# A change to a kernel

A Trainium2 kernel in raw Bass. Each change is traced through the code before it is run; then its result is given, and at the end why.

## The inputs

From the reference program:

~~~python
D_MODEL = 1024
BATCH = 1
SEQ = 256
DEPTH = 2
CHUNK = 64
EPS = 1e-6
ROPE_BASE = 10000.0
RET_HEADS = 4
RET_DIM = 128
RET_VDIM = 128
ATT_HEADS = 8
ATT_DIM = 64
ATT_LEFT_CHUNKS = 8
REL_CLIP = 128
REL_SIZE = CHUNK - 1 + REL_CLIP + 1
SB_HEADS = 16
SB_DIM = 64
SB_BLOCK = 128
N_EXPERTS = 16
N_GROUPS = 4
TOP_K = 2
D_EXPERT = 512
N_EVEN = (DEPTH + 1) // 2
N_ODD = DEPTH // 2
RET_W = RET_HEADS * RET_DIM
RET_VW = RET_HEADS * RET_VDIM
ATT_W = ATT_HEADS * ATT_DIM
EVEN_IN = 2 * RET_W + 2 * RET_VW + 3 * ATT_W
EVEN_MIX = RET_VW + ATT_W
EVEN_SPLITS = (RET_W, 2 * RET_W, 2 * RET_W + RET_VW, 2 * RET_W + 2 * RET_VW,
               2 * RET_W + 2 * RET_VW + ATT_W, 2 * RET_W + 2 * RET_VW + 2 * ATT_W)
SB_W = SB_HEADS * SB_DIM
ODD_IN = 3 * SB_W
HEAD_DIM = 64
ROPE_DIM = HEAD_DIM // 4
ROPE_THETA = 500000.0
Q_BLOCK = 128
FOX_HEADS = D_MODEL // (2 * HEAD_DIM)
NSA_HEADS = D_MODEL // (2 * HEAD_DIM)
NSA_KV_GROUPS = 2
NSA_HPG = NSA_HEADS // NSA_KV_GROUPS
def setup_inputs(seed=0):
    out = dict(first_inputs(seed))
    for name, value in second_inputs(seed + 1).items():
        if name != "x":
            out[name + "_2"] = value
    return out
def setup_inputs(seed=0):
    import zlib
    import numpy as np
    out = dict(_drawn_inputs(seed))
    spreads = {}
    factors = {'att_q_norm_g': 8.0,
     'att_k_norm_g': 3.837,
     'ev_cmp_pos_k_2': 29.431,
     'ev_cmp_pos_v_2': 4.089,
     'od_lambda_2': 8.0,
     'od_subln_g_2': 64.0,
     'att_rel_bias': 3.241}
    for name, (base, spread) in spreads.items():
        noise = np.random.default_rng([zlib.crc32(name.encode()), seed]).standard_normal(out[name].shape)
        drawn = base * np.exp(spread * noise) if base else spread * noise
        out[name] = __import__('jax').numpy.asarray(drawn.astype(out[name].dtype))
    for name, factor in factors.items():
        out[name] = (out[name] * factor).astype(out[name].dtype)
    return out
~~~

## The kernel

This version passes the check below. Parts that the changes do not touch are left out, as marked.

~~~python
import concourse.bass as bass
from concourse import mybir
from contextlib import ExitStack
import numpy as np
F32 = mybir.dt.float32
F32R = mybir.dt.float32r
I32 = mybir.dt.int32
ALU = mybir.AluOpType
ACT = mybir.ActivationFunctionType
AX = mybir.AxisListType
S, D = 256, 1024
TB = S // 128
KD = D // 128
CHUNK = 64
RET_HEADS, RET_DIM = 4, 128
ATT_HEADS = 8
HD = 64
EXPERTS, GROUPS, PER_GROUP, D_EXP = 16, 4, 4, 512
D_FF = 2816
EVEN_IN, ODD_IN, EV_IN, OD_IN = 3584, 3072, 2848, 3072
MEM_HEADS, MEM_W = 4, 256
CMP_N = 15
SLOTS = 128
RING = 3
TILE = 2048
SPLITS = 3
NEG = -1.0e30
EPS = 1e-6
# ... lines 29 to 35 stand in the diff
EVEN_ORDER = [0, 1, 4, 5, 2, 6, 3]
PASS_TILES = 6 * PER_GROUP
NORMED = {"ev_in": 9, "od_in": 19}
EV_ORDER = [3, 4, 5, 0, 1, 2]
class Count:
    def __init__(self, sem, at=0):
        self.sem, self.at, self.n = sem, at, 0
    def up(self):
        self.n += 1
        return self.sem, 1
    def now(self):
        return self.sem, self.at + self.n
class Plan:
    def __init__(self):
        self.tiles, self.chunks, self.turns, self.splits = [], [], {}, []
        self.pe_tiles = self.halves = 0
        self.evac = {"act": 0, "dve": 0}
        self.loads = [0] * RING
        self.others = {"ada": 0, "mem": 0, "sum": 0}
        self.n_turns = 0
    def tile(self, user="pe", split=True):
        n = len(self.tiles)
        self.loads[n % RING] += 16
        t = dict(n=n, slot=n % RING, loaded=self.loads[n % RING], user=user, size=TILE)
        if user == "pe":
            t["order"] = self.pe_tiles
            self.pe_tiles += 1
            if split:
                t["split"] = len(self.splits)
                self.splits.append(n)
        else:
# ... lines 67 to 91 left out
def make_plan():
    p = Plan()
    st = {"ada": [], "mem": []}
# ... lines 95 to 100 left out
                then()
        st.setdefault(name, []).append((ts, [p.chunk(ts[1], tb == 1, evac) for tb in range(TB)]))
    def proj(name, cols, evac):
        for j in range(-(-cols // 512)):
            group(name, evac, min(512, cols - 512 * j))
    def ada(count):
        for _ in range(count):
            j = len(st["ada"])
            st["ada"].append(p.tiles_of(2, user="sum" if j in SUMMED else "ada"))
            if j + 1 == IN_SPLITS[0]:
                st["ada"] += [None] * len(IN_SPLITS)
                p.others["ada"] += 2 * len(IN_SPLITS)
    def mem():
        st["mem"].append(p.tile(user="mem"))
    def experts(l):
        st[f"moe{l}"] = p.tiles_of(PASSES * PASS_TILES)[0]
    def feed_forward(l):
        st[f"ffn{l}"] = p.tiles_of(3 * FFN_STEPS)[0]
        p.evac["dve"] += 4
    def cross(l):
        t = p.tile()
        st[f"caq{l}"] = (t, [p.chunk(t, i == 1, "act") for i in range(2)])
        t = p.tile()
        st[f"cao{l}"] = (t, [p.chunk(t, i == 3, "dve") for i in range(4)])
    ada(ADA_FIRST)
    for l in range(2):
        p.turn(f"mem{l}", KD)
    p.turn("a0h1", KD)
    for j in range(7):
        group("even_in", "act")
# ... lines 131 to 137 stand in the diff
    experts(0)
    p.turn("a1h1", KD)
    for j in range(6):
        group("odd_in", "act", then=mem if j == 1 else lambda: None)
        ada(1 <= j <= ADA_ODD)
    p.turn("a1qk", 16)
    ada(ADA_A1)
    proj("odd_out", D, "dve")
    (first, low_banks), (second, high_banks) = st["odd_out"]
    for x, y in zip(low_banks, high_banks):
        p.chunks[x], p.chunks[y] = {**p.chunks[y], "q": x}, {**p.chunks[x], "q": y}
    st["odd_out"] = [(first, high_banks), (second, low_banks)]
    p.turn("a1raw", 2)
    experts(1)
    def compress():
        st["cmp"] = p.tiles_of(2, split=False)
    for j in EV_ORDER:
        group("ev_in", "act", min(512, EV_IN - 512 * j), compress if j == EV_ORDER[-1] else lambda: None)
    (_, before_last), last_two = st["ev_in"][-2][0], st["ev_in"][-1][0]
    p.used_in_order([*st["cmp"], before_last, *last_two])
    p.turn("b0sparse", 8)
    p.turn("b0forget", 8)
    proj("ev_out", D, "dve")
    mem()
    cross(0)
    mem()
    feed_forward(0)
    proj("od_in", OD_IN, "act")
    p.turn("b1q", 8)
    p.turn("b1k", 8)
# ... lines 168 to 171 left out
    assert len(st["ada"]) == 24
    return p, st
def build(nc, a, out):
# ... lines 175 to 177 left out
    with ctx:
# ... lines 179 to 234 left out
        before = CS[:, 128:256]
        strict = CS[:, 128:512]
        upto = CS[:, 512:640]
        after = CS[:, 640:768]
# ... lines 239 to 260 left out
        PS = ctx.enter_context(nc.psum_tensor("banks", [128, 8, 512], F32))
# ... lines 262 to 279 left out
        mod_ready = sem("mod_in_psum")
        mod_taken = sem("mod_taken")
# ... lines 282 to 359 left out
        FHH, FHL = PARTS[:, 4096:4608], PARTS[:, 4608:5120]
        END_HIGH, END_LOW = SCRR[:, 0:512], SCRR[:, 512:1024]
        def y_high(y, h):
            if isinstance(y, int) and y == PASSES:
                return OVER_YH[:, 512 * h:512 * (h + 1)]
            return YH[:, bass.ds(y * D + h * 512, 512)]
        def y_low(y, h):
            if isinstance(y, int) and y == PASSES:
                return NH[h][:, 0:512]
            return YL[h][:, bass.ds(y * 512, 512)]
        def scatter_bank(l, c):
            return 4 + (c + 2 * l) % 4
        def slot(n):
            return W[:, n % RING, :]
        def cols(w, lo, n, k0=0, k=KD):
            return w.rearrange("(k p) n -> p k n", p=128)[:, k0:k0 + k, lo:lo + n]
        def high(s):
            return HI[:, s % SPLITS, :]
        def low(s):
            return LO[:, s % SPLITS, :]
        def half_of(ap, i, size=TILE):
            return ap[:, i * size // 2:(i + 1) * size // 2]
        def pair(n, k):
            s = tiles[n]["split"]
            return [ap.rearrange("p (k n) -> p k n", k=k) for ap in (high(s), low(s))]
        HIGH_AHEAD, LOW_AHEAD = {"a0": (), "b0": ()}, {"a0": (), "b0": ()}
        PASS_ORDER = [("g", 0), ("u", 0), ("g", 1), ("u", 1), ("d", 0), ("g", 2), ("u", 2), ("d", 1),
                      ("g", 3), ("u", 3), ("d", 2), ("d", 3)]
        PLACE = {x: i for i, x in enumerate(PASS_ORDER)}
        STICKS = 8
# ... lines 390 to 395 stand in the diff
        def stick_logs_at(t):
            return AUX[:, 768 * (t % 2):768 * (t % 2 + 1)].rearrange("p (e n) -> p e n", e=2)
        def stick_probs_at(t):
            return AUX[:, 1536 + 768 * (t % 2):2304 + 768 * (t % 2)].rearrange("p (e n) -> p e n", e=2)
        W2K, W2V = W2[:, 0:128], W2[:, 128:192]
        TAIL = PR[:, TB * EV_IN:]
        CT, VC, VB = TAIL[:, 0:256], TAIL[:, 256:384], TAIL[:, 384:896]
        KC = TAIL[:, 1182:1246].rearrange("p (g c) -> p g c", g=2)
        KD4 = NB[:, :, 512:1024].rearrange("p t (x n) -> p t x n", x=4)
        XS = [NB[:, i, 0:512].rearrange("p (k n) -> p k n", k=16) for i in range(2)]
        XP = [NB[:, 1, 512 + 128 * i:640 + 128 * i] for i in range(2)]
        CP = NB[:, 0, 512:768].rearrange("p (t n) -> p t n", t=TB)
        PCT = TAIL[:, 926:1182]
        negsel = AUX[:, 0:1024].rearrange("p (h n) -> p h n", h=8)
        GT = ST[:, 264:312].rearrange("p (t n) -> p t n", t=TB)
        DIAG = PR[:, 6144:6400].rearrange("p (t n) -> p t n", t=TB)
        JUNK = [PR[:, 2048 + 512 * i:2560 + 512 * i] for i in range(4)]
        class Pairs:
            def __init__(self, name, P=None):
                self.name, self.wide = name, name[:2] == "ca"
                self.keys = [256, 256] if self.wide else [128, 256]
                self.width = sum(self.keys)
                self.first, self.first_out, count, self.out_banks = {
                    "a0": (0, 0, 4, [2, 3]), "b0": (4, 4, 12, [6, 7]), "ca0": (16, 12, 2, [6, 7]),
                    "ca1": (18, 14, 2, [6, 7])}[name]
                self.first_wide = {"ca0": 0, "ca1": 2}.get(name, 0)
                self.score_sets = 1 if name == "a0" else 2
                self.weight_sets = 2 if self.wide else 3
                self.deep = name != "a0"
                self.lag = 2 if self.deep else 1
# ... lines 426 to 506 left out
        def _(eng):
            def free(n, i):
                if n >= RING:
# ... lines 510 to 516 left out
                    else:
                        eng.wait_ge({"ada": ada_used, "mem": mem_used}[old["user"]], old["order"] + 1)
# ... lines 519 to 528 left out
            def ada(count=1):
                for _ in range(count):
                    j = loaded_chunks[0]
                    loaded_chunks[0] += 1
                    group(st["ada"][j], a["ada_w"][j // 12, j % 12])
# ... lines 534 to 580 left out
                                eng.wait_ge(ovf[l]["used"], n - RING + 1)
                            eng.dma_start(slot(n).rearrange("p (x n) -> p x n", x=2),
                                          whole(expert_source(l, kind, group, e, half)))\
                                .then_inc(ovf_loaded[l][n % RING], 16)
                    eng.wait_ge(ovf[l]["used"], PASS_TILES)
            def feed_forward(l):
                base = st[f"ffn{l}"]
                up, down = [a["ffn_wg_2"][l], a["ffn_wu_2"][l]], a["ffn_wd_2"][l]
                def source(i, s):
                    return up[i][s] if i < 2 else down[s - 1]
                for i in range(2):
                    load(base + i, source(i, 0))
                first_split = tiles[base]["split"]
                if tiles[base - 1]["user"] == "mem":
                    eng.wait_ge(mem_used, tiles[base - 1]["order"] + 1)
                with eng.Fori(0, (FFN_STEPS - 1) // 2) as it:
                    for j in range(6):
                        n = base + 2 + j
                        src = source(j % 3, it * 2 + 1 + j // 3)
                        for x in range(2):
                            eng.wait_ge(split_ready, 2 * (first_split + 2 + j - RING) + x + 1 + it * 12)
                            load_half(n, x, src)
                load(base + 3 * FFN_STEPS - 1, down[FFN_STEPS - 1])
            def cross(l):
                load(st[f"caq{l}"][0], a["ca_wq_2"][l])
                load(st[f"cao{l}"][0], a["ca_wo_2"][l])
            ada(ADA_FIRST)
            for j in range(7):
                group(st["even_in"][j][0], a["even_w_in"][EVEN_ORDER[j]])
                ada(ADA_EVEN.count(j))
            for n in range(len(IN_SPLITS)):
# ... lines 612 to 618 stand in the diff
            for j in range(6):
                if j == 1:
                    load(st["odd_in"][1][0][0], a["odd_w_in"][1, 0])
                    overflow(0)
                    mem()
                    eng.wait_ge(moe["scattered"], 1)
                    load(st["odd_in"][1][0][1], a["odd_w_in"][1, 1])
                else:
                    group(st["odd_in"][j][0], a["odd_w_in"][j])
                ada(1 <= j <= ADA_ODD)
            ada(ADA_A1)
            stream("odd_out", a["odd_w_out"])
            experts(1)
            for j, (ts, _) in enumerate(st["ev_in"]):
                w = a["ev_w_in_last"] if EV_ORDER[j] == EV_IN // 512 else a["ev_w_in_2"][EV_ORDER[j]]
                if j in (1, 5):
                    load(ts[0], w[0])
                    if j == 1:
                        overflow(1)
                    else:
                        for i, name in enumerate(("ev_cmp_w1_k_2", "ev_cmp_w1_v_2")):
                            load(st["cmp"][i], a[name])
                    load(ts[1], w[1])
                else:
                    group(ts, w)
            stream("ev_out", a["ev_w_out_2"])
            mem()
            cross(0)
            mem()
            feed_forward(0)
            stream("od_in", a["od_w_in_2"])
# ... lines 650 to 658 left out
        def _(eng):
# ... lines 660 to 780 left out
            def group(ts, qs, n, fresh, halfway=None, amid=None, by_half=False, done=0):
                for i, t in list(enumerate(ts))[done:]:
                    if i and halfway is not None:
                        halfway()
# ... lines 785 to 805 left out
            def project(name, width=lambda j: 512, between=lambda j: None, fresh=None, halfway=lambda j: None, state=None,
                        amid=lambda j, i: None, by_half=False, begun=False):
                for j, (ts, qs) in enumerate(st[name]):
                    if j == 0 and state is not None:
                        group_of_state(ts, qs, width(j), state)
                    else:
                        group(ts, qs, width(j), None if j else fresh, lambda: halfway(j), lambda i: amid(j, i),
                              by_half and j == 0, int(begun and j == 0))
                    between(j)
            def ada_part(j, i, bank):
# ... lines 816 to 820 left out
                else:
                    t = st["ada"][j][i]
# ... lines 823 to 829 left out
            def ada_parts(j, bank):
                for i in range(2):
                    ada_part(j, i, bank)
            def modulate(j, bank, after=0, at=0):
                acc, bank = ACC[j % 2], B[bank]
                if j in SUMMED:
                    column = ones[:, 0:1]
                    eng.wait_ge(ada_summed, 2 * (tiles[st["ada"][j][1]]["order"] + 1))
                else:
                    column = one_in_32
                    eng.wait_ge(ada_copied, STRIPS.index(j) + 1)
                if after:
                    eng.wait_ge(mod_taken, after)
                if (j % 12) // 2 in (2, 5):
                    mm = eng.matmul(bank[:, :], column.to_broadcast([128, 128]), acc, start=True, stop=True)
                else:
                    for i in range(4):
                        mm = eng.matmul(bank[:, at + i:at + i + 1], acc[:, i * 128:(i + 1) * 128], column,
                                        start=True, stop=True)
                mm.then_inc(mod_ready, 1)
# ... lines 850 to 869 left out
            def attention(pairs, between=lambda t: None, first=lambda t: None, clear=lambda t: None):
# ... lines 871 to 920 left out
                for t in range(n + 2):
# ... lines 922 to 935 left out
                    between(t)
# ... lines 937 to 1064 left out
            def scatter(m, l, high, taken, sources, between=lambda again: None):
# ... lines 1066 to 1081 left out
                between(open_first)
# ... lines 1083 to 1116 left out
            def route(l):
# ... lines 1118 to 1131 left out
                if l == 0:
                    ada_parts(15, 3)
# ... lines 1134 to 1142 left out
            def experts(l):
                route(l)
                base = st[f"moe{l}"]
                if l == 0:
                    modulate(15, 6, at=260)
# ... lines 1148 to 1175 left out
            ada_parts(0, 4)
            eng.wait_ge(consts_loaded, CONSTS)
            turn_normed("mem0")
            ada_parts(1, 5)
            modulate(0, 6)
# ... lines 1181 to 1183 left out
            ada_parts(2, 4)
            modulate(1, 7)
            stay_busy(0, 2)
            ada_part(3, 0, 5)
            modulate(2, 6, 1)
# ... lines 1189 to 1191 left out
            modulate(3, 7, 2)
# ... lines 1193 to 1214 left out
                eng.matmul(b[:, at:at + 128], s_[:, 0:128], v(0), start=True, stop=True)
                eng.matmul(b[:, at + 128:at + 256], s_[:, 128:256], v(0), start=True, stop=False)
                eng.matmul(b[:, at + 128:at + 256], s_[:, 256:384], v(1), start=False, stop=True).then_inc(ret_values, 1)
            def in_even(j):
                if j in (2, 3, 5):
                    c = {2: 4, 3: 5, 5: 6}[j]
                    modulate(c, 2 + c % 2, c - 1)
                if j == 3:
                    eng.wait_ge(heads_rotated, 1)
                    for x in range(4):
                        turn_a0(x, 256 * x)
                if j == 5:
                    eng.wait_ge(a0_normed, 1)
                    for x in range(4):
                        turn_a0(4 + x, 2048 + 256 * x)
                    eng.wait_ge(mod_taken, 7)
                    eng.wait_ge(pieces_taken, 4)
                    for h in range(2):
                        retention_scores(h)
            def within_even(j):
                if j == 6:
                    eng.wait_ge(pieces_taken, 8)
                    for h in range(2, RET_HEADS):
                        retention_scores(h)
            project("even_in", fresh=by_pair, between=in_even, halfway=within_even, by_half=True)
            eng.wait_ge(copied["act"], chunks[st["even_in"][5][1][1]]["done"])
            ada_parts(8, 6)
            for h in range(RET_HEADS):
                retention_values(h)
            modulate(7, 7, 7)
# ... lines 1245 to 1252 stand in the diff
                    eng.wait_ge(a0_mixed, 1)
                    for k in range(RET_HEADS):
                        for tb in range(TB):
                            at = S * (k % 2) + 128 * tb
                            block, by = of_normed(k, tb)
                            mm = eng.transpose(B[2 + k // 2][:, at:at + 128], block, by)
                        if k % 2:
                            mm.then_inc(feature_turned, 2)
            attention(Pairs("a0", P0), in_a0, clear=lambda t: features_wait(2) if t < 2 else None)
            eng.wait_ge(mod_taken, 13)
# ... lines 1263 to 1274 stand in the diff
            turn_normed("a1h1", (2, 2, 2, 2))
            def in_odd(j):
                if 2 <= j:
                    modulate(14 + j, 2 + j % 2, 13 + j)
            def within_odd(j):
                if j == 0:
                    eng.wait_ge(mem_taken, 1)
            project("odd_in", fresh=by_pair, between=in_odd, halfway=within_odd)
            eng.wait_ge(mod_taken, 20)
            P1 = pview(ODD_IN)
            eng.wait_ge(copied["act"], chunks[st["odd_in"][-1][1][-1]]["done"])
            stay_busy(0, 4)
            turn("a1qk", lambda i, tb: P1[:, tb, i * 128:(i + 1) * 128])
            turns_taken("a1qk")
            def stick_scores(t):
                b = stick_banks(t)
                for e in range(2):
                    eng.matmul(b[:, e, :], stick_ident, stick_mask, start=True, stop=False, skip_group_check=True)
                for to, keys, asks in ((slice(0, 256), slice(0, 128), slice(0, 256)),
                                       (slice(256, 384), slice(128, 256), slice(128, 256))):
                    for e in range(2):
                        rows = slice(HD * e, HD * (e + 1))
                        mm = eng.matmul(b[:, e, to], QK[rows, 8 + t, keys], QK[rows, t, asks], start=False, stop=False,
                                        skip_group_check=True)
                return mm
            eng.wait_ge(consts_made, STICK_MADE)
            for t in range(STICKS + 2):
                if t < STICKS:
                    if t >= STICK_SETS:
                        eng.wait_ge(stick_probs, t - STICK_SETS + 1)
                    stick_scores(t).then_inc(stick_scored, 1)
                if 1 <= t <= STICKS:
                    stay_busy(4, 9 if t == 1 else 0)
                    eng.wait_ge(stick_logs, t)
                    b, L = stick_banks(t - 1), stick_logs_at(t - 1)
                    for e in range(2):
                        eng.matmul(b[:, e, :], minus_upto, L[:, e, :], start=False, stop=False, skip_group_check=True)
                        mm = eng.matmul(b[:, e, 128:256], minus_ones, L[:, e, 256:384], start=False, stop=True,
                                        skip_group_check=True)
                    mm.then_inc(stick_summed, 1)
                if t >= 2:
                    eng.wait_ge(stick_probs, t - 1)
                    if t >= 3:
                        eng.wait_ge(stick_split, t - 2)
                    A = stick_probs_at(t - 2)
                    for e in range(2):
                        h, rows = 2 * (t - 2) + e, slice(HD * e, HD * (e + 1))
                        v = [P1[:, jb, 2048 + HD * h:2048 + HD * (h + 1)] for jb in range(TB)]
# ... lines 1323 to 1330 stand in the diff
            wh, wl = [ap(tiles[first_tile]["split"]).rearrange("p (k n) -> p k n", k=4) for ap in (high, low)]
            for tb, q in enumerate(first_chunks):
                bank_free(q)
                mm = products(B[4 + q % 4][:, :], [(tokens(k, tb), (wh[:, k, :], wl[:, k, :])) for k in range(4)], stop=False)
            mm.then_inc(*used.up())
            eng.wait_ge(mod_taken, 24)
            eng.wait_ge(stick_split, STICKS)
            project("odd_out", begun=True, halfway=lambda j: turn_first_halves(1) if j else shift_products(1))
            experts(1)
            P2 = pview(EV_IN)
            LF = ST[:, 0:256].rearrange("p (t n) -> p t n", t=TB)
            HC = ST[:, 0:60]
            def sparse_source(i, tb):
                return P2[:, tb, 1544 + i * 128:1672 + i * 128] if i < 4 else KD4[:, tb, i - 4, :]
            def in_ev(j):
                if j == 3:
                    eng.wait_ge(heads_rotated, 2)
                    turn("b0sparse", sparse_source)
                if j == 4:
                    for i in range(2):
                        eng.wait_ge(cmp_dve, 2 + i)
                        mm = eng.matmul(B[2 + i][:, 128:160], XP[i], sum4, start=True, stop=True)
                    mm.then_inc(cmp_pe, 1)
            def amid_ev(j, i):
                if (j, i) == (4, 1):
                    eng.wait_ge(gates_copied, 1)
                    eng.wait_ge(cmp_dve, 1)
                    for i, t in enumerate(st["cmp"]):
                        loaded(t)
                        w1 = slot(t).rearrange("p (k n) -> p k n", k=16)
                        for k in range(16):
# ... lines 1362 to 1383 left out
            project("ev_in", lambda j: min(512, EV_IN - 512 * EV_ORDER[j]), in_ev, None, within_ev, after_experts(1), amid_ev)
# ... lines 1385 to 1416 left out
            project("ev_out")
# ... lines 1418 to 1518 left out
            project("od_in", halfway=within_od, state=fed)
# ... lines 1520 to 1527 left out
            project("od_out", fresh=lambda k: features_wait(), amid=lambda j, i: turn_heads(1) if (j, i) == (0, 0) else None)
# ... lines 1529 to 1531 left out
        def _(eng):
# ... lines 1533 to 1700 left out
            def attention(pairs, ahead=(), between=lambda t: None):
# ... lines 1702 to 1721 left out
                for t in range(n + 1 + pairs.lag):
# ... lines 1723 to 1735 left out
                    between(t)
# ... lines 1737 to 1835 left out
            def experts(l):
# ... lines 1837 to 1844 left out
                if l == 0:
                    copy_ada(15, 3)
# ... lines 1847 to 1871 left out
            def copy_ada(j, bank):
                eng.wait_ge(ada_used, 2 * (STRIPS.index(j) + 1))
                eng.activation(ACC[j % 2], B[bank][:, :], ACT.Copy).then_inc(ada_copied, 1)
# ... lines 1875 to 1906 left out
                at = 512 * EVEN_ORDER[j]
                splits(min(end - 1, tiles[ts[1]]["split"] + 3))
                if j == 4:
                    root(32, HD)
                for tb, q in enumerate(qs):
                    eng.wait_ge(by_name[chunks[q]["ready"][0]], chunks[q]["ready"][1])
                    if j in (2, 3):
                        eng.activation(a0_squares(tb, j), B[4 + q % 4][:, :], ACT.Square).then_inc(a0_squared, 1)
                    eng.activation(P0[:, tb, at:at + 512], B[4 + q % 4][:, :], ACT.Silu if j == 6 else ACT.Copy)\
                        .then_inc(copied["act"], 1)
                if j == 3:
                    for x in range(4):
                        take_a0(x)
                if j == 5:
                    for x in range(4):
                        take_a0(4 + x, AG[:, x // 2:x // 2 + 1])
                    splits(end)
            copy_ada(8, 6)
            for h in range(RET_HEADS):
                eng.wait_ge(ret_values, 2 * (h // 2) + 2)
                for tb in range(TB):
                    at = 256 * (h % 2) + 128 * tb
                    eng.activation(P0[:, tb, 128 * h:128 * (h + 1)], B[2 + h // 2][:, at:at + 128], ACT.Square,
                                   accum_out=VAR[:, 4 * tb + h:4 * tb + h + 1]).then_inc(ret_squared, 1)
            eng.wait_ge(ret_squared, TB * RET_HEADS)
            take_root(VAR, 8, RET_DIM)
            def in_a0(t):
                if t == 1:
                    for i in range(2):
                        features[0] += 2
# ... lines 1937 to 1943 stand in the diff
                if t in (3, 4):
                    split_half()
# ... lines 1946 to 1951 stand in the diff
            splits(tiles[st["moe0"]]["split"] + 1)
            take_first_halves(0)
            norm_and_take_raw(0)
            experts(0)
            norm_x(2)
            eng.wait_ge(scales_ready, 4)
            take_turned("a1h1", feature, lambda i: (SCL[:, 2, i:i + 1], MOD[:, 1, i:i + 1]), True)
            take_mem(0, B[5].rearrange("p (a n) -> p a n", a=2))
            P1 = pview(ODD_IN)
            take_project("odd_in", lambda j, tb: P1[:, tb, j * 512:(j + 1) * 512],
                         tiles[st["odd_in"][-1][0][1]]["split"] + 1)
            take_turned("a1qk", lambda i: QK[:, i, :], lambda i: (HD ** -0.5, None) if i < 8 else None)
            eng.preload_act_table_set("natural_log_exp_and_others")
            for t in range(STICKS + 3):
                if t < STICKS:
                    eng.wait_ge(stick_scored, t + 1)
                    g = stick_logs_at(t)
                    eng.activation(g, stick_banks(t), ACT.Abs).then_inc(*done.up())
                    eng.wait_ge(*done.now())
                    eng.activation(g, g, ACT.Exp, scale=-1.0).then_inc(*done.up())
                    eng.wait_ge(*done.now())
                    eng.activation(g, g, ACT.Ln, bias=1.0).then_inc(stick_log, 1)
                if 1 <= t <= STICKS:
                    eng.wait_ge(stick_summed, t)
                    if t >= 3:
                        eng.wait_ge(stick_valued, t - 2)
                    eng.activation(stick_probs_at(t - 1), stick_banks(t - 1), ACT.Exp).then_inc(stick_probs, 1)
                if 2 <= t < STICKS + 2:
                    eng.wait_ge(stick_valued, t - 1)
                    eng.activation(HH[:, t - 2, :], B[6][:, 0:S], ACT.Copy).then_inc(stick_high, 1)
# ... lines 1982 to 2032 left out
            def cross(l):
# ... lines 2034 to 2042 left out
                attention(Pairs(f"ca{l}"), between=lambda t: warm(ACT.Sqrt) if t == 2 else None)
# ... lines 2044 to 2132 left out
        def _(eng):
# ... lines 2134 to 2214 left out
            def fold_gains(l):
                eng.wait_ge(scales_ready, 3 * l + 2)
                V(RWG, RW[:, :, :], wide(SCL[:, 2 * l + 1, :].unsqueeze(2), 128, KD, EXPERTS), ALU.mult).then_inc(*vec.up())
                eng.tensor_copy(ROUTER_SHIFT, B[2][:, 0:EXPERTS]).then_inc(scales_ready, 1)
# ... lines 2219 to 2228 left out
            def project(name, end=len(plan.splits), between=lambda j: None, before=lambda j: None):
                for j, (ts, _) in enumerate(st[name]):
                    before(j)
                    splits(min(end, tiles[ts[1]]["split"] + 3))
                    between(j)
# ... lines 2234 to 2330 left out
            def low_state(gain, units, between=lambda u: None):
                for u in units:
# ... lines 2333 to 2339 left out
                    between(u)
# ... lines 2341 to 2361 left out
            def attention(pairs, ahead=(), between=lambda t: None, divided=lambda t: None):
# ... lines 2363 to 2388 left out
                for t in range(n + 2 + pairs.lag):
# ... lines 2390 to 2410 left out
                    between(t)
# ... lines 2412 to 2445 left out
            def copy_ada(j, bank):
                eng.wait_ge(ada_used, 2 * (STRIPS.index(j) + 1))
                eng.tensor_copy(ACC[j % 2], B[bank][:, :]).then_inc(ada_copied, 1)
            ada_at = [0]
            def ada_steps(count):
                for _ in range(count):
                    n, k = divmod(ada_at[0], KD)
                    ada_at[0] += 1
                    j = SUMMED[n]
                    acc, t = ACC[j % 2], tiles[st["ada"][j][k // 4]]
                    w = slot(t["n"]).rearrange("p (k n) -> p k n", k=4)[:, k % 4]
                    if k % 2 == 0:
                        eng.wait_ge(w_loaded[t["slot"]][k % 4 // 2], t["loaded"])
                    if k == 0:
                        eng.wait_ge(mod_ready, j - 1)
                        ins = eng.tensor_scalar(acc, w, CF[:, 0:1], None, ALU.mult)
                    else:
                        if k % 2 == 0:
                            eng.wait_ge(ada_summed, 4 * n + k // 2)
                        else:
                            settle()
                        ins = eng.scalar_tensor_tensor(out=acc, in0=w, scalar=CF[:, k:k + 1], in1=acc, op0=ALU.mult,
                                                       op1=ALU.add)
                    ins.then_inc(*(vec.up() if k % 2 == 0 else (ada_summed, 1)))
            ada_taken = [0]
            def ada_take(j, bank, at=0):
                l, i = j // 12, j % 12
                if i == 4:
                    eng.wait_ge(gates_loaded, 16 * (l + 1))
                eng.wait_ge(mod_ready, j + 1)
                bank, to = B[bank], MOD[:, l, 4 * i:4 * i + 4]
                ada_taken[0] += 1
                if i // 2 in (2, 5):
                    g = GB[:, int(i // 2 == 5), (i % 2) * 512:(i % 2 + 1) * 512]
                    V(g, bank[:, :], g, ALU.add).then_inc(mod_taken, 1)
                else:
                    V(to, bank[:, at:at + 4], ABF[:, l, 4 * i:4 * i + 4], ALU.add).then_inc(mod_taken, 1)
                if i in (3, 9):
                    n = 2 * l + i // 6
                    eng.wait_ge(mod_taken, ada_taken[0])
                    at = 8 + 24 * (i // 6)
                    eng.scalar_tensor_tensor(out=SCL[:, n, :], in0=MOD[:, l, at:at + 8], scalar=1.0, in1=GM[:, n, :],
                                             op0=ALU.add, op1=ALU.mult).then_inc(scales_ready, 1)
# ... lines 2489 to 2664 left out
            def experts(l):
# ... lines 2666 to 2668 left out
                if l == 0:
                    ada_take(15, 6, 260)
# ... lines 2671 to 2694 left out
            copy_ada(0, 4)
# ... lines 2696 to 2699 left out
            copy_ada(1, 5)
            ada_take(0, 6)
            take_turned("mem1", lambda i: MEM_HT[1][:, i, :], lambda i: (GM[:, 11, i:i + 1], None))
            eng.wait_ge(turned, turns["mem1"][0] + KD)
            copy_ada(2, 4)
            eng.wait_ge(x_loaded, 16)
            normalise(lambda tb: X[:, tb, :])
            ada_take(1, 7)
            ada_take(2, 6)
            copy_ada(3, 5)
            split_half()
            ada_take(3, 7)
# ... lines 2712 to 2715 left out
            def in_even(j):
                if j in (2, 3, 5):
                    c = {2: 4, 3: 5, 5: 6}[j]
                    ada_take(c, 2 + c % 2)
# ... lines 2720 to 2736 left out
                                                    AX.X, ALU.add)
                    ins.then_inc(var_ready, 1)
                if j == 4:
                    root(32)
                    eng.wait_ge(copied["act"], chunks[st["even_in"][3][1][1]]["done"])
                    for tb in range(TB):
                        q = P0[:, tb, 2048:3072].rearrange("p (h n) -> p h n", h=16)
                        ins = V(q, q, wide(RSD[:, 16 * tb:16 * tb + 16].unsqueeze(2), 128, 16, HD), ALU.mult)
                    ins.then_inc(a0_normed, 1)
            splits(tiles[st["even_in"][0][0][1]]["split"] + 1)
            project("even_in", tiles[st["even_in"][-1][0][1]]["split"], in_even,
                    lambda j: ada_steps(KD) if j in ADA_EVEN else None)
            eng.wait_ge(late_loaded, BIAS)
            for h in range(RET_HEADS):
                if h == 2:
                    splits(tiles[st["even_in"][-1][0][1]]["split"] + 1)
                eng.wait_ge(ret_scores, h + 1)
                V(SCR[:, h, :], B[(2, 3, 0, 1)[h]][:, 0:384], SCR[:, h, :], ALU.mult).then_inc(ret_decayed, 1)
            eng.wait_ge(bias_masked, 1)
            ada_take(7, 7)
            def in_a0(t):
                if t == 0:
                    root(8)
                    eng.wait_ge(copied["act"], chunks[st["even_in"][-1][1][-1]]["done"])
                    for h in range(RET_HEADS):
                        for tb in range(TB):
                            at = 256 * (h % 2) + 128 * tb
                            ins = eng.scalar_tensor_tensor(out=NB[:, tb, 128 * h:128 * (h + 1)], in0=B[2 + h // 2][:, at:at + 128],
                                                           scalar=RSD[:, 4 * tb + h:4 * tb + h + 1],
                                                           in1=P0[:, tb, 1536 + 128 * h:1664 + 128 * h], op0=ALU.mult, op1=ALU.mult)
# ... lines 2767 to 2774 stand in the diff
                        parts[0] += 2
                        eng.wait_ge(features_high, parts[0])
# ... lines 2777 to 2788 stand in the diff
            take_turned("a1h1", feature, lambda i: (SCL[:, 2, i:i + 1], MOD[:, 1, i:i + 1]), True)
            def in_odd(j):
                if j >= 2:
                    ada_take(14 + j, 2 + j % 2)
            eng.tensor_scalar(minus_upto, before, 1.0, None, ALU.subtract).then_inc(*vec.up())
            eng.tensor_scalar(minus_ones, ones, -1.0, None, ALU.mult).then_inc(*vec.up())
            eng.tensor_copy(stick_ident, ident).then_inc(*vec.up())
            eng.tensor_scalar(stick_mask, strict, 1.0, 2.0 ** 100, ALU.subtract, ALU.mult).then_inc(*vec.up())
            settle()
            eng.memset(FINI[:, :], 0.0).then_inc(consts_made, 1)
            project("odd_in", tiles[st["odd_in"][-1][0][1]]["split"] + 1, in_odd,
                    lambda j: ada_steps(KD) if 1 <= j <= ADA_ODD else None)
            take_turned("a1qk", lambda i: QK[:, i, :], lambda i: (HD ** -0.5, None) if i < 8 else None)
            for t in range(STICKS + 3):
                if t < STICKS:
                    eng.wait_ge(stick_log, t + 1)
                    g = stick_logs_at(t)
                    eng.scalar_tensor_tensor(out=g, in0=stick_banks(t), scalar=0.0, in1=g, op0=ALU.max, op1=ALU.add)\
                       .then_inc(stick_logs, 1)
                    ada_steps(2)
                if 2 <= t < STICKS + 2:
# ... lines 2810 to 2820 stand in the diff
            norm_and_take_raw(1)
            experts(1)
            POSF = SCR[:, 0, 64:66]
            ANG, N_, CSB = SCR[:, 0, 0:32], SCR[:, 0, 32:64], SCR[:, 4, 0:32]
            a4 = ANG.rearrange("p (c t n) -> p c t n", c=2, t=TB)
            TWO_PI = 2.0 * np.pi
            MAGIC = 12582912.0
            c1 = 6.28125
            c2 = 0.0019350051879882812
            c3 = TWO_PI - c1 - c2
            def turns_off(c_):
                settle()
                eng.scalar_tensor_tensor(out=ANG, in0=N_, scalar=-float(c_), in1=ANG, op0=ALU.mult, op1=ALU.add)\
                   .then_inc(*vec.up())
            def angles(u):
                if u == 8:
                    eng.tensor_copy(POSF, PI[:, :]).then_inc(*vec.up())
                    settle()
                    for c in range(2):
                        V(a4[:, c], wide(POSF.unsqueeze(2), 128, TB, 8), wide(inv_freq.unsqueeze(1), 128, TB, 8), ALU.mult)\
                            .then_inc(*vec.up())
                if u == 9:
                    settle()
                    for c in range(2):
                        n_, x_ = N_.rearrange("p (c n) -> p c n", c=2)[:, c], ANG.rearrange("p (c n) -> p c n", c=2)[:, c]
                        eng.tensor_scalar(n_, x_, 1.0 / TWO_PI, 0.25 * (1 - c), ALU.mult, ALU.add).then_inc(*vec.up())
                if u in (10, 11):
                    settle()
                    eng.tensor_scalar(N_, N_, (MAGIC, -MAGIC)[u - 10], None, ALU.add).then_inc(*vec.up())
                if u in (12, 13, 14):
                    turns_off((c1, c2, c3)[u - 12])
# ... lines 2852 to 3103 left out
            project("od_in", tiles[st["od_in"][-1][0][1]]["split"] + 2, in_od, before_od)
# ... lines 3105 to 3193 left out
    at = len(lead)
# ... lines 3195 to 3230 left out
    at = np.clip(np.arange(S)[:, None] - np.arange(S)[None, :], -(CHUNK - 1), 128) + CHUNK - 1
# ... lines 3232 to 3248 left out
~~~

## The check

Each version is built for the chip and then run in the instruction-level simulator with its race detector on. The run must end, and the outputs must be finite and agree with the reference within bounds. A version can fail by a data race, a semaphore race, a deadlock, NaN or inf, wrong values, a read of memory that it has not written, or a refusal by the build. The simulator fills memory that was never written with NaN and refuses most reads of bytes that still belong to an earlier tile. The race detector takes semaphore waits and drains, with what follows from them, as order. Queue order serves between TensorE's matmuls and transposes, except in the row-tile case below; on another engine it does not order a compute instruction's write after an earlier compute instruction's read, whatever the distance. It also counts as data races, when nothing orders them, two engines on one PSUM bank and 32-partition quadrant, reads included; two matmuls from different row tiles of one tiling mode into one bank and quadrant; and two Pool instructions in which different Q7 cores both read or both write the same 16 partitions, the cores being counted from each operand's start partition. A wait on an engine's compute instruction covers its earlier compute instructions. Most reads of SBUF or PSUM bytes last written under another tensor's name are refused, padding included.

## Change 1, to the kernel above

~~~diff
--- before.py
+++ after.py
@@ -29,7 +29,7 @@
 FFN_STEP = 256
 FFN_STEPS = D_FF // FFN_STEP
 PASSES = GROUPS
-ADA_FIRST, ADA_EVEN, ADA_A0, ADA_OUT, ADA_ODD, ADA_A1 = 4, (1, 2, 4, 5), 3, 2, 4, 4
+ADA_FIRST, ADA_EVEN, ADA_A0, ADA_OUT, ADA_ODD, ADA_A1 = 4, (1, 2, 4, 5), 2, 2, 5, 3
 SUMMED = (4, 5, 6, 7, 16, 17, 18, 19, 20, 21, 22, 23)
 IN_SPLITS = (8, 9, 10)
 MEM_ORDER = [("k", 0), ("v", 0), ("v", 1), ("k", 1)]
@@ -131,7 +131,7 @@
         ada(ADA_EVEN.count(j))
     ada(ADA_A0)
     for j in range(2):
-        ada(j)
+        ada(2 * j)
         group("even_out", "dve")
     ada(ADA_OUT - 1)
     p.turn("a0raw", 2)
@@ -390,6 +390,7 @@
         STICK_SETS = 3
         minus_upto, minus_ones = SCR[:, 0, 0:128], SCR[:, 0, 128:256]
         stick_ident, stick_mask = PARTS[:, 4096:4224], PARTS[:, 4224:4608]
+        LAST_CHUNKS = {1: 20, 4: 21, 6: 22, 8: 23}
         def stick_banks(t):
             at = 2 * (t % STICK_SETS)
             return PS[:, at:at + 2, 0:384]
@@ -612,7 +613,7 @@
                 ada_in_splits(n)
             ada(ADA_A0)
             for j in range(2):
-                ada(j)
+                ada(2 * j)
                 group(st["even_out"][j][0], a["even_w_out"][j])
             ada(ADA_OUT - 1)
             experts(0)
@@ -1245,8 +1246,9 @@
             eng.wait_ge(ada_copied, STRIPS.index(8) + 1)
             ada_parts(9, 6)
             def in_a0(t):
-                modulate(8 + t, 7 if t <= 4 else 1, 8 + t if t <= 4 else 0)
-                if t <= 3:
+                if t <= 4:
+                    modulate(8 + t, 7, 8 + t)
+                if t <= 2:
                     eng.wait_ge(ada_copied, STRIPS.index(9 + t) + 1)
                     ada_parts(10 + t, 6)
                 if t == 1:
@@ -1263,12 +1265,13 @@
             def within_out(j):
                 if j == 0:
                     eng.wait_ge(out_split, PAIR_OUTS["a0"])
+                    ada_parts(13, 1)
                     ada_parts(14, 0)
                     shift_products(0)
                 else:
-                    modulate(14, 1, at=4)
+                    modulate(14, 1, 14, 4)
                     turn_first_halves(0)
-            project("even_out", halfway=within_out)
+            project("even_out", between=lambda j: None if j else modulate(13, 1), halfway=within_out)
             experts(0)
             eng.wait_ge(moe["multiplied"], 2)
             mem_steps(16, [half_of(B[5], i, 512) for i in range(2)])
@@ -1323,8 +1326,8 @@
                         eng.matmul(B[6][rows, 0:256], v[0], A[:, e, 0:256], start=True, stop=False)
                         mm = eng.matmul(B[6][rows, 128:256], v[1], A[:, e, 256:384], start=False, stop=True)
                     mm.then_inc(stick_valued, 1)
-                if t in (2, 4, 6, 8):
-                    modulate(19 + t // 2, 7, 19 + t // 2)
+                if t in LAST_CHUNKS:
+                    modulate(LAST_CHUNKS[t], 7, LAST_CHUNKS[t])
             stay_busy(0, 4)
             (first_tile, _), first_chunks = st["odd_out"][0]
             split(first_tile)
@@ -1937,7 +1940,7 @@
                         eng.wait_ge(feature_turned, features[0])
                         eng.activation(HH[:, 2 * i:2 * i + 2, :].rearrange("p k n -> p (k n)"), B[2 + i][:, :], ACT.Copy)\
                             .then_inc(features_high, 2)
-                if t <= 3:
+                if t <= 2:
                     copy_ada(10 + t, 6)
                 if t == 3:
                     eng.wait_ge(ada_used, 2 * (STRIPS.index(IN_SPLITS[-1]) + 1))
@@ -1946,6 +1949,7 @@
             copy_ada(9, 6)
             attention(Pairs("a0", P0), HIGH_AHEAD["a0"], in_a0)
             splits(tiles[st["even_out"][-1][0][1]]["split"])
+            copy_ada(13, 1)
             copy_ada(14, 0)
             take_project("even_out", None, tiles[st["even_out"][-1][0][1]]["split"] + 1)
             square_first_halves(0)
@@ -2767,8 +2771,8 @@
                     ins.then_inc(a0_mixed, 1)
                 if t in (4, 5):
                     split_half()
-                if t <= 5:
-                    ada_take(8 + t, 7 if t <= 4 else 1)
+                if t <= 4:
+                    ada_take(8 + t, 7)
             def low_in_a0(t):
                 if t == 2:
                     for i in range(2):
@@ -2777,12 +2781,16 @@
                         hl, hh = [ap[:, 2 * i:2 * i + 2, :].rearrange("p k n -> p (k n)") for ap in (HL, HH)]
                         V(hl, B[2 + i][:, :], hh.bitcast(F32), ALU.subtract).then_inc(features_split, 2)
             attention(Pairs("a0", P0), LOW_AHEAD["a0"], in_a0, low_in_a0)
+            def behind_even_out(j):
+                if j == 0:
+                    fold_gains(0)
+                    ada_take(13, 1)
             def in_even_out(j):
                 if j:
                     ada_take(14, 1, 4)
                     splits(tiles[st["moe0"]]["split"] + 1)
             add_projected("even_out", 0, tiles[st["even_out"][-1][0][1]]["split"] + 1, in_even_out,
-                          lambda j: None if j else fold_gains(0))
+                          behind_even_out)
             norm_and_take_raw(0)
             experts(0)
             norm_x()
@@ -2810,11 +2818,11 @@
                     eng.wait_ge(stick_high, t - 1)
                     V(HL[:, t - 2, :], B[6][:, 0:S], HH[:, t - 2, :].bitcast(F32), ALU.subtract).then_inc(stick_split, 1)
                 if t < STICKS:
-                    ada_steps(2)
+                    ada_steps(1)
                 if t == STICKS:
                     splits(at_split[0] + 1)
-                if t in (2, 4, 6, 8):
-                    ada_take(19 + t // 2, 7)
+                if t in LAST_CHUNKS:
+                    ada_take(LAST_CHUNKS[t], 7)
                 if t > STICKS:
                     splits(at_split[0] + 1)
             add_projected("odd_out", 0, behind=lambda j: None if j else fold_gains(1))
~~~

### Trace

1. The hunks, in order.
- Constants: `ADA_A0` 3→2, `ADA_ODD` 4→5, `ADA_A1` 4→3. They set where ada chunks sit in the weight ring.
- Plan: `ada(j)` becomes `ada(2 * j)` before each `even_out` group.
- `LAST_CHUNKS = {1: 20, 4: 21, 6: 22, 8: 23}`, new.
- Loader: the same `ada(2 * j)`.
- TensorE `in_a0`: `modulate(13, 1, 0)` at t=5 and `ada_parts(13, 6)` at t=3 go, with the wait `ada_copied >= STRIPS.index(12)+1`.
- TensorE `within_out`: `ada_parts(13, 1)` is added; `modulate(14, 1, 14, 4)` gains a `mod_taken` wait; `modulate(13, 1)` runs after group 0. Bank 1, `ACC[1]`.
- TensorE stick loop: `modulate` by `LAST_CHUNKS`, bank 7.
- ScalarE: `copy_ada(13, 6)` becomes `copy_ada(13, 1)` after the attention.
- VectorE: `ada_take(13, 1)` moves behind `fold_gains(0)`; `ada_steps(KD)` runs for j=1..5; the second `ada_steps(2)` becomes `ada_steps(1)`; `ada_take` by `LAST_CHUNKS`.

2. Do the chunk counts still reach 24? First 4 (0-3), even 4 (4-7), `IN_SPLITS` 8-10, `ADA_A0` = 2 gives 11, 12, `ada(2)` at j=1 gives 13, 14, `ADA_OUT - 1` gives 15, the odd groups j=1..5 give 16-20, and `ADA_A1` gives 21-23. The total is 24, and the plan and loader hunks agree. VectorE steps: 5×8 in `odd_in` plus 3 per t for 8 values of t give 40+24 = 64, which is 8 chunks × `KD`.

3. Ring order around `even_out`. The tiles are group 0 (a, b), chunk 13 (two), chunk 14 (two), group 1 (two). `halfway` fires before tile b, so TensorE consumes a, 13, 14, b. With `RING = 3`, 13's first tile reuses the slot of chunk 12's second tile, 13's second reuses a's slot, and 14's first reuses b's. Split tiles are freed by the split rather than by TensorE, as `eng.wait_ge(split_ready, ...)` in `feed_forward` shows. ScalarE's `splits(tiles[st["even_out"][-1][0][1]]["split"])` splits b and group 1's first tile c before `copy_ada(13, 1)`. c loads after 14's first tile is used, and TensorE's `ada_parts(14, 0)` has no printed wait on a copy. With `SPLITS = 3`, c's split slot belongs to the split three back, an `even_in` or in-splits tile that is long used. The body of `ada_part` is left out; the printed lines give no cycle.

4. `ACC[1]` for chunk 13. `copy_ada(13, 1)` writes `ACC[1]`, last read by `modulate(11)` at t=3. It waits on `ada_used` for chunk 13, whose matmuls come later on TensorE, so the wait covers that read. `copy_ada(14, 0)` writes `ACC[0]` after `modulate(12)` by the same argument. `STRIPS` order stays 12, 13, 14, 15 on both `ada_used` and `ada_copied`.

5. Bank 1, first write. `ada_parts(13, 1)` writes bank 1 after `out_split >= PAIR_OUTS["a0"]`. That is the wait that guards `ada_parts(14, 0)` on the neighbouring score bank, and it follows the end of the attention chain. The readers of bank 1 inside `attention` are left out. `modulate(13, 1)` waits `ada_copied >= STRIPS.index(13)+1`, so it overwrites columns 0:4 only after ScalarE has read the bank. i = 1, so these are four one-column matmuls.

6. Bank 1, the readers. `ada_take(13, 1)` waits `mod_ready >= 14`. The modulates run 0-7, then 8-12 in `in_a0`, then 13, which makes 14 increments. `modulate(14, 1, 14, 4)` waits `mod_taken >= 14`, the count that take 13 raises, so TensorE's write and VectorE's read of the same bank and quadrant are ordered. Is there a cycle? Take 13 sits behind group 0's add and `fold_gains(0)`, which reads `B[2]` from `shift_products(0)`, issued earlier in `within_out(0)`. TensorE has by then done group 1's first tile, which needs split c from VectorE. The body of `add_projected` is left out, so the place of split c relative to `behind(0)` cannot be read. Either order is satisfiable, since `modulate(13, 1)` precedes group 1 on TensorE and needs only ScalarE's copy. `turn_first_halves(0)` follows and needs nothing later than take 13.

7. Does `eng.wait_ge(mod_taken, 13)` after the attention still hold? Takes 0-12 give 13, all done by t=4.

8. Chunk 20 in `odd_in`. VectorE's `before(5)` runs `ada_steps(KD)` for chunk 20, and at k=0 it waits `mod_ready >= 19`, which is `modulate(18)`. TensorE issues that in `between(4)`, after `mod_taken >= 17` (take 16, done at j=2) and chunk 18's sum (`before(3)`). Chunk 20 writes `ACC[0]`, whose last reader is that same `modulate(18)`, so the wait orders it. Group 5's two tiles precede chunk 20's in the ring; the first must be split by VectorE before `before(5)`. At j=4, `splits(min(end, tiles[ts[1]]["split"] + 3))` reaches `end` = last split + 1, so both are split. Chunk 20's first tile reuses the slot of chunk 19's second, summed in `before(4)`; its second reuses group 5's first, already split. The loads are free.

9. Stick loop sums, 3 steps per t starting at chunk 21, k=0.
- t=0: k0-2 of 21. k=0 waits `mod_ready >= 20`, `modulate(19)` in `between(5)`.
- t=1: k3-5, then `ada_take(20, 7)` waits `mod_ready >= 21`. TensorE's `modulate(20, 7, 20)` at the end of its t=1 needs `stick_logs >= 1`, chunk 20's sum and `mod_taken >= 20`, all already met.
- t=2: k6, k7 of 21, then k0 of 22, which waits `mod_ready >= 21`, met; `ACC[0]` is safe.
- t=4: chunk 22 reaches k6. `ada_take(21)` waits on TensorE's t=4, which needs `stick_logs >= 4`, `stick_split >= 2` and `mod_taken >= 21`, all raised earlier by VectorE.
- t=5: k7 of 22, k0 of 23 waits `mod_ready >= 22`, met at TensorE's t=4.
- t=6: `modulate(22)` needs chunk 22 complete, done at t=5.
- t=7: chunk 23 ends, 24 steps. t=8: `modulate(23, 7, 23)` and take 23 give `mod_taken` 24.

The `ada_summed >= 4n + k//2` waits follow n and k only, so pacing leaves them intact.

10. Bank 7 at t=1. Each `modulate(c, 7, c)` waits for take c-1. Is bank 7 free one trip earlier than before? The `a1qk` turns are closed by `turns_taken("a1qk")` before the loop. The `odd_in` chunks in banks 4-7 are closed by the `copied["act"]` wait. Stick sets use banks 0-5 and values bank 6. `stay_busy(4, 9)` is left out; it precedes the modulate on TensorE's own queue, where the Trainium skill, in TensorE: Matmul & The Clock Gate, has matmuls finish in program order.

11. Ring in the stick loop: chunks 21-23 are loaded in the order of use, then the `odd_out` tiles. The first of these reuses the slot of chunk 22's second tile, released by `ada_summed` at t=5, before the split at t=8.

12. Weighing. Counts, `ACC` reuse and the modulate and take chains all close on printed waits. The riskiest new access is the reuse of bank 1 for chunk 13: `out_split`, then `ada_copied`, then `modulate(14, 1, 14, 4)` waiting `mod_taken >= 14` close it. Residual risk lies in unprinted bodies: a race on bank 1 or a ring deadlock near `even_out`. The forecast is a pass.

Verdict before the run: it passes the check (chance of passing: 77 in 100).

### Result

The version passed the check.

## Why change 1 passed

A near version failed with a data race:

~~~text
PsumBankConflict: PSUM bank conflict (core 0): DVE READ(banks) and the earlier PE WRITE(banks) both use PSUM bank 1, partitions 0-31, and nothing orders them: the earlier instruction is PE instruction #730 and engine DVE is only synchronized with PE instructions through #726.
Prior Instruction I-2587 :  PE Matmult out=[dt.float32@banks_set+519:[[4096, 128], [1, 1]]] in=[dt.float32@constants_set+1508:[[1541, 128], [1, 1]], dt.float32@row_gains_set+2432:[[3072, 128], [1, 128]]] start_tensor_calc=True stop_tensor_calc=True tile_size=(128, 128) tile_position=(0, 0)  update:S[mod_in_psum]++1
[cut]
~~~

From that version to this one:

~~~diff
--- before.py
+++ after.py
@@ -1270,8 +1270,7 @@
                     shift_products(0)
                 else:
-                    modulate(13, 1)
-                    modulate(14, 1, at=4)
+                    modulate(14, 1, 14, 4)
                     turn_first_halves(0)
-            project("even_out", halfway=within_out)
+            project("even_out", between=lambda j: None if j else modulate(13, 1), halfway=within_out)
             experts(0)
             eng.wait_ge(moe["multiplied"], 2)
@@ -2783,11 +2782,14 @@
                         V(hl, B[2 + i][:, :], hh.bitcast(F32), ALU.subtract).then_inc(features_split, 2)
             attention(Pairs("a0", P0), LOW_AHEAD["a0"], in_a0, low_in_a0)
+            def behind_even_out(j):
+                if j == 0:
+                    fold_gains(0)
+                    ada_take(13, 1)
             def in_even_out(j):
                 if j:
-                    ada_take(13, 1)
                     ada_take(14, 1, 4)
                     splits(tiles[st["moe0"]]["split"] + 1)
             add_projected("even_out", 0, tiles[st["even_out"][-1][0][1]]["split"] + 1, in_even_out,
-                          lambda j: None if j else fold_gains(0))
+                          behind_even_out)
             norm_and_take_raw(0)
             experts(0)
~~~

The weakest place is PSUM bank 1, which chunks 13 and 14 now share during `even_out`. `modulate(13, 1)` writes columns 0:4, `ada_take(13, 1)` reads them on VectorE after `mod_ready >= 14`, and `modulate(14, ...)` writes columns 4:8. In `modulate(14, 1, 14, 4)` the `after` argument adds `eng.wait_ge(mod_taken, after)` with 14, the count that take 13 raises (takes 0 to 13).

The rule is in the check and in the Trainium skill, PSUM — Partial Sum Buffer: two engines on one bank and quadrant collide even at disjoint columns. Message and page agree.

The near version issued `modulate(13, 1)` and `modulate(14, 1, at=4)` back to back with no such wait. Its message shows DVE synchronized through #726 and the unordered write at #730, four matmuls later. I-2587 writes at offset 519 = 512 + 7, the last column of chunk 14, and updates `mod_in_psum`. The reader is `ada_take(13, 1)`: #727 to #730 are the four matmuls of chunk 14, so #726 is the last one of `modulate(13, 1)`, whose `mod_ready` that take waits for. The repair also moves `modulate(13, 1)` to the end of group 0 and that take from `in_even_out(1)` to `behind_even_out`.

`modulate(14, 1, at=4)` also stands in the original kernel. There take 13 was issued in `in_a0` at t=5; the printed `eng.wait_ge(mod_taken, 13)` covers only takes 0 to 12, and `eng.wait_ge(out_split, PAIR_OUTS["a0"])` also stands before that modulate, but the lines that raise `out_split` are not printed, so what ordered take 13 there cannot be read.

The trace in hindsight. The forecast was right. Step 6 decided it: it paired `ada_take(13, 1)` with the write of chunk 14 in the same bank and closed it with `mod_taken >= 14`, the wait whose absence the near version reports. One detail of step 3 is false: with `RING = 3`, c comes six tiles after a and so reuses the slot of chunk 13's second tile, not of chunk 14's first (that is the slot of group 1's second tile). The split of c therefore needs chunk 13 used but not chunk 14, which leaves the step's conclusion standing. Step 3 rested on the unprinted `ada_part` and `split` bodies, and its claim that c's split slot was "long used" was a guess. Step 5 rested on unprinted readers of bank 1 in `attention`, step 6 on `add_projected`, step 10 on `stay_busy` and `turns_taken`. The run settles the ring deadlock near `even_out` and the bank 1 and bank 7 races for the simulator's detector; a run on a chip is not run.

To carry over. When a change puts two results into different columns of one PSUM bank, and another engine reads the first without waiting for the second, check that the second TensorE write is ordered after that read (here by a wait on the semaphore that the read raises), because the reader's wait on the first write does not order it against the second.
